# A change to a kernel

A Trainium2 kernel in Tile. Each change is traced through the code before it is run; then its result is given, and at the end why.

## The inputs

From the reference program:

~~~python
D_MODEL = 2048
BATCH = 1
SEQ = 256
DEPTH = 1
HEAD_DIM = 128
N_HEADS = 4
BRANCH_WIDTH = N_HEADS * HEAD_DIM
N_BRANCHES = 4
DIFF_DIM = HEAD_DIM // 2
IDX_HEADS = 16
IDX_DIM = 64
TOPK_MAX = 256
DILATED_CONFIGS = ((128, 1), (512, 4), (2048, 16))
N_BUCKETS = 32
MAX_DISTANCE = 2048
BLOCK_Q = 128
RMS_EPS = 1e-6
N_BIAS_HEADS = 3 * N_HEADS
QKV_COLS = 3 * BRANCH_WIDTH
IN_SIZES = (N_BRANCHES * BRANCH_WIDTH, N_BRANCHES * D_MODEL, QKV_COLS, IDX_HEADS * IDX_DIM,
            IDX_DIM, IDX_HEADS, QKV_COLS, N_HEADS, QKV_COLS, QKV_COLS)
IN_OFFSETS = tuple(int(o) for o in np.cumsum(IN_SIZES)[:-1])
N_IN = int(sum(IN_SIZES))
kernel_name = 'hybrid_dsa_fox_diff_dilated_gated'
_drawn_inputs = setup_inputs
def setup_inputs(seed: int = 0) -> dict:
    key = jax.random.key(seed)
    ks = jax.random.split(key, 13)
    def nrm(k, shape, scale):
        return scale * jax.random.normal(k, shape, jnp.float32)
    return {
        'x': nrm(ks[0], (BATCH, SEQ, D_MODEL), 1.0),
        'norm_w': 1.0 + nrm(ks[1], (DEPTH, D_MODEL), 0.05),
        'w_in': nrm(ks[2], (DEPTH, D_MODEL, N_IN), D_MODEL ** -0.5),
        'fox_b_f': 4.0 + nrm(ks[3], (DEPTH, N_HEADS), 1.0),
        'diff_lq1': nrm(ks[4], (DEPTH, DIFF_DIM), 0.1),
        'diff_lk1': nrm(ks[5], (DEPTH, DIFF_DIM), 0.1),
        'diff_lq2': nrm(ks[6], (DEPTH, DIFF_DIM), 0.1),
        'diff_lk2': nrm(ks[7], (DEPTH, DIFF_DIM), 0.1),
        'diff_subln_w': 1.0 + nrm(ks[8], (DEPTH, HEAD_DIM), 0.05),
        'w_branch': nrm(ks[9], (DEPTH, N_BRANCHES, BRANCH_WIDTH, D_MODEL), BRANCH_WIDTH ** -0.5),
        'w_out': nrm(ks[10], (DEPTH, D_MODEL, D_MODEL), D_MODEL ** -0.5),
        'rel_bias': nrm(ks[11], (N_BUCKETS, N_BIAS_HEADS), 0.5),
        'final_norm_w': 1.0 + nrm(ks[12], (D_MODEL,), 0.05),
    }
def setup_inputs(seed=0):
    import zlib
    import numpy as np
    out = dict(_drawn_inputs(seed))
    spreads = {}
    factors = {'diff_lk1': 7.163, 'diff_lq2': 7.573, 'diff_lk2': 2.886, 'diff_subln_w': 4.313}
    for name, (base, spread) in spreads.items():
        noise = np.random.default_rng([zlib.crc32(name.encode()), seed]).standard_normal(out[name].shape)
        drawn = base * np.exp(spread * noise) if base else spread * noise
        out[name] = jnp.asarray(drawn.astype(out[name].dtype))
    for name, factor in factors.items():
        out[name] = (out[name] * factor).astype(out[name].dtype)
    return out
~~~

## The kernel

This version passes the check below. Parts that the changes do not touch are left out, as marked.

~~~python
import math
from collections import deque
from contextlib import ExitStack
import numpy as np
import concourse.bass as bass
import concourse.tile as tile
from concourse import mybir
from concourse.masks import make_identity
from concourse._compat import with_exitstack
F32 = mybir.dt.float32
F32R = mybir.dt.float32r
AF = mybir.ActivationFunctionType
ALU = mybir.AluOpType
P = 128
S = 256
D = 2048
KC = D // P
NH = 4
IH = 16
NB = 4
EPS = 1e-6
LAMBDA_INIT = 0.8 - 0.6 * math.exp(-0.0)
NEG = -1.0e30
FILL = -1.0e37
# ... lines 25 to 33 stand in the diff
SIZES = (2048, 8192, 1536, 1024, 64, 16, 1536, 4, 1536, 1536)
OFFS = [0]
for _s in SIZES:
    OFFS.append(OFFS[-1] + _s)
(O_Z, O_G, O_DSA, O_IQ, O_IK, O_IW, O_FOX, O_FF, O_DIFF, O_DIL) = OFFS[:10]
NBUCKETS = 32
VLEN = 383
# ... lines 41 to 44 left out
def shape_constants():
    oh = np.zeros((NBUCKETS + 2, VLEN), np.float32)
    for i in range(VLEN):
# ... lines 48 to 52 left out
        mult = int(d <= 128) + int(d % 4 == 0) + int(d % 16 == 0)
        oh[NBUCKETS + 1, i] = math.log(mult) if mult else NEG
# ... lines 55 to 59 left out
class Raw:
    def __init__(self, slot, src, k0, nk, c0, n):
        self.slot, self.src, self.k0, self.nk, self.c0, self.n = slot, src, k0, nk, c0, n
        self.tile = self.then = None
class Unit:
    def __init__(self, raw, mm, post=(), need=(), start=(), pre=(), frees=None, loads=None):
        self.raw, self.k0, self.nk, self.n = raw, raw.k0, raw.nk, raw.n
        self.mm, self.post = mm, list(post)
        self.need, self.start, self.pre = list(need), list(start), list(pre)
# ... lines 69 to 75 stand in the diff
    def lo(self, k):
# ... lines 77 to 83 stand in the diff
    nc = tc.nc
    x = x[0]
    w_in = w_in[0]
    w_out = w_out[0]
    w_branch = w_branch[0]
    out = out[0]
    const = ctx.enter_context(tc.tile_pool(name="const", bufs=1))
    big = ctx.enter_context(tc.tile_pool(name="big", bufs=1))
    wp = ctx.enter_context(tc.tile_pool(name="wp", bufs=3))
    pm = ctx.enter_context(tc.tile_pool(name="pm", bufs=1, space=bass.MemoryType.PSUM))
    pa = ctx.enter_context(tc.tile_pool(name="pa", bufs=4, space=bass.MemoryType.PSUM))
    dram = ctx.enter_context(tc.tile_pool(name="dram", bufs=1, space=bass.MemoryType.DRAM))
    actx = ExitStack()
    at = actx.enter_context(tc.tile_pool(name="at", bufs=1))
# ... lines 98 to 100 left out
    def main_ps(name):
        i = banks.popleft()
        ps = pm.tile([P, 512], F32, name=name, tag=f"pm{i}")
        bank_of[id(ps)] = (i, ps)
        return ps
    def done(*tiles):
        for ps in tiles:
            if id(ps) in bank_of:
                banks.append(bank_of.pop(id(ps))[0])
    def att_ps(name):
        return pa.tile([P, 512], F32, name=name, tag="pa")
    waiting = [deque() for _ in range(SLOTS)]
    def load(r, parts=1, part=None):
        if not part:
            r.tile = wp.tile([P, 2048], F32, name="raw", tag=f"raw{r.slot}", bufs=1)
        step = r.nk // parts
        for i in range(0, r.nk, step) if part is None else (part * step,):
            dst = r.tile[:, i * r.n:(i + step) * r.n].rearrange("p (k n) -> p k n", k=step)
            rows = slice((r.k0 + i) * P, (r.k0 + i + step) * P)
            pieces = r.c0 if isinstance(r.c0, tuple) else ((r.c0, r.n),)
            o = 0
            for c, n in pieces:
                with nc.allow_non_contiguous_dma(reason="a few narrow columns"):
                    nc.sync.dma_start(dst[:, :, o:o + n],
                                      r.src[rows, c:c + n].rearrange("(k p) n -> p k n", p=P))
                o += n
        if r.then:
            r.then()
    def free(raws):
        for r in raws:
            if waiting[r.slot]:
                load(waiting[r.slot].popleft())
    def plus(to, of, op=ALU.add):
        nc.vector.tensor_tensor(to.tile, of.tile, to.tile, op=op)
    def plus_dram(to, of):
# ... lines 136 to 160 stand in the diff
    ones = const.tile([P, P], F32, name="ones")
    nc.vector.memset(ones, 1.0)
    ident = const.tile([P, P], F32, name="ident")
    make_identity(nc, ident)
    mhalf = const.tile([P, 4], F32, name="mhalf")
    nc.gpsimd.memset(mhalf, -0.5)
    tri = const.tile([P, P], F32, name="tri")
    nc.gpsimd.affine_select(out=tri, in_=ones, compare_op=ALU.is_ge, fill=0.0, base=0,
                            pattern=[[1, P]], channel_multiplier=-1)
    def row_bcast(name, src, n):
        t_ = const.tile([P, n], F32, name=name)
        nc.gpsimd.dma_start(t_, bass.AP(tensor=src.tensor, offset=src.offset, ap=[[0, P], [1, n]]))
        return t_
    oh_sb = at.tile([34, VLEN], F32, name="oh_sb", tag="rel", bufs=2)
    nc.gpsimd.dma_start(oh_sb, oh)
    co_sb = const.tile([34, 13], F32, name="co_sb")
    nc.gpsimd.dma_start(co_sb, co)
    nc.gpsimd.dma_start(co_sb[0:32, 0:12], rel_bias)
    bf_sb = row_bcast("bf_sb", fox_b_f, 4)
    lam_in = at.tile([P, 4, 64], F32, name="lam_in", tag="t256", bufs=4)
    for i, s_ in enumerate((lq1, lk1, lq2, lk2)):
        nc.gpsimd.dma_start(lam_in[:, i], bass.AP(tensor=s_.tensor, offset=s_.offset,
                                                  ap=[[0, P], [1, 64]]))
# ... lines 184 to 190 stand in the diff
        nc.sync.dma_start(xs[:, :, sl], x[:, sl].rearrange("(t p) d -> p t d", p=P))
    def prep_x(i):
        tps = {}
        for c in (2 * i, 2 * i + 1):
            tps[c] = att_ps("tp")
            for t in range(2):
                nc.tensor.transpose(tps[c][:, t * P:(t + 1) * P], xs[:, t, c * P:(c + 1) * P], ident)
        for c, tp in tps.items():
            src = tp[:, :S]
            nc.scalar.activation(hT[:, c, 0], src, AF.Copy, scale=nwT[:, c:c + 1])
            nc.vector.scalar_tensor_tensor(hT[:, c, 1], src, nwT[:, c:c + 1],
                                           hT[:, c, 0].bitcast(F32),
                                           op0=ALU.mult, op1=ALU.subtract)
    ssq = const.tile([P, 2], F32, name="ssq")
    rst = const.tile([P, 2], F32, name="rst")
    rst8 = const.tile([P, 2], F32, name="rst8")
    rsth = const.tile([P, 2], F32, name="rsth")
# ... lines 208 to 215 left out
        nc.gpsimd.tensor_scalar(rst8, rst, 0.125, None, op0=ALU.mult)
        nc.gpsimd.tensor_scalar(rsth, rst, HSCALE, None, op0=ALU.mult)
# ... lines 218 to 229 left out
    V = {}
    def toeplitz(dst, h, n):
        nc.gpsimd.dma_start(dst, bass.AP(tensor=vdr.tensor, offset=vdr.offset + h * VLEN,
                                         ap=[[1, P], [VLEN, n], [1, S]]))
# ... lines 234 to 258 left out
    def tok_units(src, c0, act, slots, evict, name, need=(), start=()):
        st = {}
        units = []
        nk = 4 * len(slots)
        for i, slot in enumerate(slots):
            def mm(u, h, k0=4 * i):
                if k0 + h == 0:
                    st["ps"] = [main_ps(name) for _ in range(2)]
# ... lines 267 to 273 left out
    def tok_mm(ps, u, h, act, k0, nk, t, cols=slice(None)):
# ... lines 275 to 278 left out
    def three(ps, act, u, k, first, last, cols=slice(None), on=False):
# ... lines 280 to 283 left out
    def T_hi(ps, u, k0, j, k, m=P):
# ... lines 285 to 287 left out
    def T_lo(ps, u, k0, j, k, m=P):
        nc.tensor.matmul(ps[:m, :S], u.lo(k)[:, j * P:j * P + m], hT[:, k0 + k, 0],
                         start=False, stop=k0 + k == KC - 1)
    def T_units(c0, evict, name, slots, ps_of=main_ps):
        st = {}
        units = []
        for k0 in range(0, KC, 4):
            def mm(u, h, between=None, k0=k0):
                if k0 + h == 0:
                    st["ps"] = [ps_of(name) for _ in range(4)]
                ps = st["ps"]
                for f in (T_hi, T_lo):
                    for k in (2 * h, 2 * h + 1):
                        for j in range(4):
                            f(ps[j], u, k0, j, k)
                        if between is not None:
                            between()
                            between = None
            units.append(Unit(Raw(slots[k0 // 4], w_in, k0, 4, c0, 512), mm))
        units[-1].post += [lambda: evict(st["ps"]), lambda: done(*st["ps"])]
        return units
    def add_halves(dst, ps, scale=None, m=P):
        tmp = at.tile([P, S], F32, name="halves", tag="t256", bufs=4)
        if scale is None:
            nc.scalar.activation(tmp[:m], ps[:m, S:], AF.Copy)
            nc.vector.tensor_tensor(dst, ps[:m, :S], tmp[:m], op=ALU.add)
        else:
# ... lines 315 to 349 stand in the diff
        def plain(k0, two):
            def mm(u, h):
                for t, bank in enumerate(two):
                    new = bank not in st
                    if new:
                        st[bank] = main_ps(name)
                    act = whole(t, k0)
                    for k in (2 * h, 2 * h + 1):
# ... lines 358 to 400 stand in the diff
            self.d1, self.d2 = self.dst()
            nc.scalar.activation(self.d2[:, 0], ps, AF.Copy, scale=self.s2[:, 0:1])
        def u2(self, ps):
            d = self.d2[:, 0]
            nc.vector.scalar_tensor_tensor(d, ps, self.s2[:, 0:1], d, op0=ALU.mult,
                                           op1=ALU.subtract)
        def u3(self, ps):
            nc.scalar.activation(self.d2[:, 1], ps, AF.Copy, scale=self.s2[:, 1:2])
        def c12(self, ps):
            d = self.d2[:, 0]
            nc.vector.scalar_tensor_tensor(d, ps, self.s2[:, 0:1], d, op0=ALU.mult,
                                           op1=ALU.subtract)
        def c22(self, ps):
            d = self.d2[:, 1]
            nc.vector.scalar_tensor_tensor(d, ps, self.s2[:, 1:2], d, op0=ALU.mult,
                                           op1=ALU.subtract)
        def c11(self, ps):
            d = self.d1[:, 0]
            nc.vector.scalar_tensor_tensor(d, ps, self.s1[:, 0:1], d, op0=ALU.mult, op1=ALU.add)
        def c21(self, ps):
            nc.scalar.activation(self.d1[:, 1], ps, AF.Copy, scale=self.s1[:, 1:2])
    class Gate(Tok):
        def c12(self, ps):
            super().c12(ps)
            nc.scalar.activation(self.d2[:, 0], self.d2[:, 0], AF.Sigmoid)
        def c22(self, ps):
            super().c22(ps)
            nc.scalar.activation(self.d2[:, 1], self.d2[:, 1], AF.Sigmoid)
        def c11(self, ps):
            super().c11(ps)
            nc.scalar.activation(self.d1[:, 0], self.d1[:, 0], AF.Sigmoid)
# ... lines 432 to 449 stand in the diff
            for j in range(0, 4, 2):
                tp = att_ps("turn")
                for i in range(2):
                    for t in range(2):
                        nc.tensor.transpose(tp[:, i * S + t * P:i * S + (t + 1) * P],
                                            src[:, t, (j + i) * P:(j + i + 1) * P], ident)
                nc.scalar.activation(dst[:, j0 + j:j0 + j + 2],
                                     tp.rearrange("p (i s) -> p i s", i=2), AF.Copy)
                yield
        def qk_thread():
            V["qk"] = at.tile([P, 8, S], F32, name="qk", tag="qk")
            q_, k_ = V["q_"], V["k_"]
            yield from turn(q_, V["qk"], 0)
            yield from turn(k_, V["qk"], 4)
        def z_thread():
            z_ = V["z_"]
            sg = big.tile([P, 2, 512], F32, name="sg", tag="g", bufs=4)
            nc.scalar.activation(sg, z_, AF.Sigmoid)
            nc.vector.tensor_tensor(z_, z_, sg, op=ALU.mult)
            yield
# ... lines 470 to 482 stand in the diff
    wi = at.tile([P, 2, IH], F32, name="wi")
    fl = at.tile([P, 2, 4], F32, name="fl")
    cumc = at.tile([P, 2, 4], F32, name="cumc")
    ncum = at.tile([4, S], F32, name="ncum")
    ncd = dram.tile([4, S], F32, name="ncd")
    msT = at.tile([P, S], F32, name="msT", tag="t256", bufs=4)
    def misc_mm(u, h):
        if h == 0:
            u.ps = main_ps("ps_misc")
# ... lines 492 to 494 left out
    def misc_thread():
        nc.vector.tensor_tensor(kiT, msT[0:64], rrow[0:64], op=ALU.mult)
        for half in (slice(0, 64), slice(64, 128)):
            nc.scalar.activation(ki_hi[half], kiT, AF.Copy)
# ... lines 499 to 532 left out
    def fox_thread():
        ncb = big.tile([P, 4, S], F32, name="ncb", tag="g", bufs=4)
        nc.gpsimd.dma_start(ncb, bass.AP(tensor=ncd.tensor, offset=ncd.offset,
# ... lines 536 to 538 left out
        for h in range(NH):
            yield
            for t in range(2):
                nc.vector.scalar_tensor_tensor(fox_bias(t, h), ncb[:, h, :(t + 1) * P],
                                               cumc[:, t, h:h + 1], mask[:, BR[t]],
                                               op0=ALU.add, op1=ALU.add)
    def ev_misc(u):
        add_halves(msT[:84], u.ps, m=84)
        done(u.ps)
    V["qi"] = {}
    def ev_iq(ps, i):
        qf = big.tile([P, 4, S], F32, name="qf", tag="y")
        for j in range(4):
            add_halves(qf[:, j], ps[j])
        active.append(("", stack_thread(qf, i)))
    def stack_thread(qf, i):
        for e in range(2):
            yield
            st = V["qi"][i, e] = big.tile([P, 4, S], F32R, name="qi", tag="g", bufs=4)
            own, other = slice(64 * e, 64 * e + 64), slice(64 - 64 * e, 128 - 64 * e)
            nc.scalar.activation(st[own], qf[own], AF.Copy)
            nc.vector.tensor_tensor(st[other], qf[own], st[own].bitcast(F32), op=ALU.subtract)
    selb = [at.tile([P, S], F32, name=f"sc{t}") for t in range(2)]
    def index_thread(t):
        yield
        n = (t + 1) * P
        sc = selb[t]
        qi = V["qi"]
        for j2 in range(4):
            for e in range(2):
                ps = att_ps("ps_ix")
# ... lines 570 to 597 left out
    SL = (slice(0, 128), slice(128, 384))
    BR = (slice(127, None, -1), slice(None, None, -1))
    def logits(ps, h, lo_p, hi_p):
        qk = V["qk"]
# ... lines 602 to 604 left out
    def softmax(ps, bias_of):
# ... lines 606 to 608 left out
        for t in range(2):
            b1, b2 = bias_of(t)
            src = ps[:, SL[t]]
            if b2 is not None:
                nc.vector.tensor_tensor(lg[:, SL[t]], src, b2, op=ALU.add)
                src = lg[:, SL[t]]
# ... lines 615 to 646 left out
        for _ in range(2 * h):
            yield
        ps = att_ps("lps")
# ... lines 650 to 668 left out
    def diff_thread(b, h):
        if h == 0:
            V["yT"] = big.tile([P, 4, 2, S], F32R, name="yT", tag="y")
        for _ in range(2 * h):
# ... lines 673 to 697 left out
        on = at.tile([P, S], F32, name="on", tag="t256", bufs=4)
# ... lines 699 to 705 left out
        for t in range(2):
            nc.vector.tensor_scalar(on[:, t * P:(t + 1) * P], o[:, t * P:(t + 1) * P],
                                    ms[:, t:t + 1], 1.0 - LAMBDA_INIT,
                                    op0=ALU.mult, op1=ALU.mult)
        yield
        yield
        ot = att_ps("otd")
        for t in range(2):
            nc.tensor.transpose(ot[:, t * P:(t + 1) * P], on[:, t * P:(t + 1) * P], ident)
        yield from put_y(h, ot[:, :S], scale=sub_sb[:, 0:1])
    V["g"] = {}
    def gate_units(b, i):
        def dst():
            for n in (2 * i, 2 * i + 1):
# ... lines 720 to 774 stand in the diff
        nc.vector.tensor_tensor(xf[:, t, sl], ps, xf[:, t, sl], op=ALU.add)
        sq = V["mg"].tile([P, 512], F32, name="sq", tag="sq", bufs=2)
        nc.scalar.activation(sq[:, :n], xf[:, t, sl], AF.Square, accum_out=fs[:, t, i:i + 1])
        if scale:
            nc.gpsimd.tensor_tensor(xf[:, t, sl], xf[:, t, sl], fw[:, sl], op=ALU.mult)
    def partial(t):
        part = V["mg"].tile([P, 1], F32, name="part", tag="part", bufs=2)
        nc.vector.reduce_sum(part, V["fs"][:, t, :3 + t], axis=mybir.AxisListType.X)
        nc.vector.tensor_scalar(part, part, 1.0 / D, EPS, op0=ALU.mult, op1=ALU.add)
        return part
    def final(t, n, part):
        xf, fs, fw = V["xf"], V["fs"], V["fw"]
        rs = V["mg"].tile([P, 1], F32, name="rs", tag="rs", bufs=2)
        nc.vector.tensor_scalar(rs, fs[:, t, 3 + t:4 + t], 1.0 / D, part[:, 0:1],
                                op0=ALU.mult, op1=ALU.add)
        nc.gpsimd.tensor_tensor(rs, rs, mhalf[:, 0:1], op=ALU.pow)
        cuts = [0, 512, 1024, 1536, D] if n == 512 else [0, 256, 896, 1408, D]
        for i in range(4):
            sl = slice(cuts[i], cuts[i + 1])
            if i == 3:
# ... lines 795 to 797 left out
                end = slice(D - n, D)
                nc.vector.scalar_tensor_tensor(xf[:, t, end], xf[:, t, end], rs, fw[:, end],
                                               op0=ALU.mult, op1=ALU.mult)
            elif i == 1:
                nc.scalar.activation(xf[:, t, sl], xf[:, t, sl], AF.Copy, scale=rs)
            else:
                nc.vector.tensor_scalar(xf[:, t, sl], xf[:, t, sl], rs, None, op0=ALU.mult)
            nc.sync.dma_start(out[t * P:(t + 1) * P, sl], xf[:, t, sl])
    def m_act(k):
        return V["mT"][:, k, 0], V["mT"][:, k, 1]
    class Out:
        def add(self, ps, t, c, op=ALU.add):
            d = V["xf"][:, t, c * 512:(c + 1) * 512]
            if op is ALU.add:
                nc.vector.tensor_tensor(d, d, ps, op=op)
            else:
                nc.vector.tensor_tensor(d, d, ps, op=ALU.subtract)
        def p1(self, ps):
# ... lines 816 to 821 stand in the diff
            self.add(ps, 1, 1, ALU.subtract)
        def c12(self, ps):
            out_col(ps, 0, 512, 512, 1)
        def c22(self, ps):
            out_col(ps, 1, 512, 512, 1)
        def c11(self, ps):
# ... lines 828 to 835 stand in the diff
                for t in range(2):
                    out_col(ps[t], t, n * 512, 512, n)
            return tok_units(w_out, n * 512, m_act, slots, ev, "ps_o")
        st = []
        def mm(u, h):
            if u.k0 + h == 0:
                V["ps"] = [main_ps("ps_o") for _ in range(3)]
            tok_mm(V["ps"][0], u, h, m_act, u.k0, KC, 0)
            if h:
                st.append(u)
            if len(st) == 4:
                part = partial(0)
                out_col(V["ps"][0], 0, 1536, 512, 3, scale=False)
                final(0, 512, part)
                for i in range(2):
                    for v_ in st:
                        for h_ in range(2):
                            tok_mm(V["ps"][1 + i][:, :S], v_, h_, m_act, v_.k0, KC, 1,
                                   slice(i * S, (i + 1) * S))
                    if i == 1:
                        part = partial(1)
                    out_col(V["ps"][1 + i][:, :S], 1, 1536 + i * S, S, 3 + i, scale=i == 0)
                final(1, S, part)
        units = [Unit(Raw(slots[i], w_out, 4 * i, 4, n * 512, 512), mm) for i in range(4)]
        units[-1].keep = True
        return units
    def att_threads(b, fn):
        return [(f"att{b}", (lambda h=h: fn(b, h))) for h in range(NH)]
    misc = Unit(Raw(3, w_in, 0, KC, ((O_IK, 80), (O_FF, 4)), 84), misc_mm,
                start=[("index", misc_thread), ("const", const_thread)])
    misc.post.append(lambda: ev_misc(misc))
# ... lines 867 to 873 stand in the diff
        units += qkvz_units(b, off, scale, att_threads(b, fn))
        for i in range(2):
            units += gate_units(b, i)
        for n in range(4):
            units += branch_units(b, n)
        if b == 0:
            units[-1].start.append(("fox", fox_thread))
        elif b < 3:
# ... lines 882 to 891 stand in the diff
            nc.tensor.matmul(warm[:, :P], ones, ones, start=True, stop=True)
    load_x(0)
    load(units[0].raw, 4, 0)
    load(units[0].raw, 4, 1)
    load_x(1)
    load(units[0].raw, 2, 1)
    for p_ in range(2, 8):
        load_x(p_)
        load(units[p_ // 2].raw, 2, p_ % 2)
    for u in units[4:]:
# ... lines 902 to 907 stand in the diff
    nc.vector.tensor_copy(nwT, nwp[:, :16])
    prep_x(0)
    split(units[0], 0, parts=2, part=0)
    split(units[0], 0, parts=2, part=1)
    spin(WARM2)
    active = []
    def begin(u):
        for s_ in u.start:
            name, f = s_ if isinstance(s_, tuple) else ("", s_)
            active.append((name, f()))
    def run_threads(only=None):
        for item in list(active):
# ... lines 920 to 925 left out
    for p_ in range(2 * RAMP):
# ... lines 927 to 929 left out
        q_ = p_ + 1
        def ahead():
            if q_ == 1:
                prep_x(1)
            split(units[q_ // 2], q_ % 2)
        if p_ == 0:
            units[0].mm(units[0], 0, between=ahead)
        else:
            ahead()
            units[i].mm(units[i], p_ % 2)
        if p_ % 2:
            for f in units[i].post:
# ... lines 942 to 969 stand in the diff
        since += u.cost
        if since >= PACE:
            since = 0
            run_threads()
        begin(u)
    while active:
        run_threads()
    actx.close()
_INS = ['x', 'norm_w', 'w_in', 'fox_b_f', 'diff_lq1', 'diff_lk1', 'diff_lq2', 'diff_lk2',
        'diff_subln_w', 'w_branch', 'w_out', 'rel_bias', 'final_norm_w']
def kernel(**inputs):
    import concourse.bacc as _bacc
    from concourse.bass_utils import run_bass_kernel_spmd as _run
# ... lines 983 to 987 left out
    for name, a in given:
        a = np.ascontiguousarray(a)
        arrays[f"in_{name}_dram"] = a
        args.append(nc.dram_tensor(f"in_{name}_dram", a.shape, mybir.dt.from_np(a.dtype),
                                   kind="ExternalInput").ap())
    args.append(nc.dram_tensor("out_0_dram", (1, S, D), F32, kind="ExternalOutput").ap())
# ... lines 994 to 997 left out
~~~

## The check

Each version is built for the chip and then run in the instruction-level simulator with its race detector on. The run must end, and the outputs must be finite and agree with the reference within bounds. A version can fail by a data race, a semaphore race, a deadlock, NaN or inf, wrong values, a read of memory that it has not written, or a refusal by the build. The simulator fills memory that was never written with NaN and refuses most reads of bytes that still belong to an earlier tile. Tile gives a tile its slot at its first write; tiles of one tag take their slots in the order in which the code first writes them, while other ready work may be reordered; a deadlock over slots is found when the kernel is built.

## Change 1, to the kernel above

~~~diff
--- before.py
+++ after.py
@@ -25,9 +25,10 @@
 MARK = -3.0e38
 TOPK = 64
 HSCALE = P ** -0.5
-HALVES = 6
+HI = 8
+LO = 6
 PACE = 20
-SLOTS = 5
+SLOTS = 6
 WARM = 6
 WARM2 = 4
 RAMP = 6
@@ -69,7 +70,7 @@
         self.after = []
         self.frees = [raw] if frees is None else list(frees)
         self.loads = [raw] if loads is None else list(loads)
-        self.parts = [None, None]
+        self.parts = [[None, None], [None, None]]
         self.cost = 24
     def hi(self, k):
         return self.part(k, 0)
@@ -77,7 +78,7 @@
         return self.part(k, 1)
     def part(self, k, i):
         half = self.nk // 2
-        return self.parts[k // half][i][:, k % half * self.n:(k % half + 1) * self.n]
+        return self.parts[i][k // half][:, k % half * self.n:(k % half + 1) * self.n]
 @with_exitstack
 def body(ctx: ExitStack, tc, x, norm_w, w_in, fox_b_f, lq1, lk1, lq2, lk2, subln_w,
          w_branch, w_out, rel_bias, final_w, oh, co, out):
@@ -136,25 +137,38 @@
         nc.gpsimd.dma_start(to.tile.rearrange("p (k n) -> p k n", k=of.nk),
                             of.src[of.k0 * P:(of.k0 + of.nk) * P, of.c0:of.c0 + of.n]
                             .rearrange("(k p) n -> p k n", p=P), accum_op=ALU.add)
-    def split(u, h, hi=None, lo=None, parts=1, part=None):
+    def split_hi(u, h, kept=None, parts=1, part=None):
         n_ = u.nk // 2 * u.n
         if not part:
-            if hi is None:
-                hi = wp.tile([P, 1024], F32R, name="whi", tag="whi", bufs=HALVES)
-                lo = wp.tile([P, 1024], F32R, name="wlo", tag="wlo", bufs=HALVES)
-            u.parts[h] = (hi[:, :n_], lo[:, :n_])
-        hi, lo = u.parts[h]
+            if kept is None:
+                u.parts[0][h] = wp.tile([P, 1024], F32R, name="whi", tag="whi", bufs=HI)[:, :n_]
+            else:
+                u.parts[0][h] = kept[:, 2 * h, :n_]
         raw = u.raw.tile[:, h * n_:(h + 1) * n_]
         step = n_ // parts
         for i in range(parts) if part is None else (part,):
             s_ = slice(i * step, (i + 1) * step)
-            nc.scalar.activation(hi[:, s_], raw[:, s_], AF.Copy)
-            nc.vector.tensor_tensor(lo[:, s_], raw[:, s_], hi[:, s_].bitcast(F32),
-                                    op=ALU.subtract)
+            nc.scalar.activation(u.parts[0][h][:, s_], raw[:, s_], AF.Copy)
+    def split_lo(u, h, kept=None, parts=1, part=None):
+        n_ = u.nk // 2 * u.n
+        if not part:
+            if kept is None:
+                u.parts[1][h] = wp.tile([P, 1024], F32R, name="wlo", tag="wlo", bufs=LO)[:, :n_]
+            else:
+                u.parts[1][h] = kept[:, 2 * h + 1, :n_]
+        raw = u.raw.tile[:, h * n_:(h + 1) * n_]
+        step = n_ // parts
+        for i in range(parts) if part is None else (part,):
+            s_ = slice(i * step, (i + 1) * step)
+            nc.vector.tensor_tensor(u.parts[1][h][:, s_], raw[:, s_],
+                                    u.parts[0][h][:, s_].bitcast(F32), op=ALU.subtract)
         if h == 1:
             for f in u.after:
                 f()
             free(u.frees)
+    def split(u, h, parts=1, part=None):
+        split_hi(u, h, None, parts, part)
+        split_lo(u, h, None, parts, part)
     nw = const.tile([16, P], F32, name="nw")
     nc.scalar.dma_start(nw, norm_w.rearrange("o (c p) -> (o c) p", p=P))
     nc.scalar.preload_act_table_set("sigmoid_and_others")
@@ -184,7 +198,7 @@
     sub_sb = const.tile([P, 1], F32, name="sub_sb")
     nc.gpsimd.dma_start(sub_sb, subln_w.rearrange("o p -> p o"))
     hT = big.tile([P, KC, 2, S], F32R, name="hT", tag="r1")
-    xs = big.tile([P, 2, D], F32, name="xs", tag="m")
+    xs = big.tile([P, 2, D], F32, name="xs", tag="sf")
     nwT = const.tile([P, 16], F32, name="nwT")
     def load_x(i):
         sl = slice(i * 256, (i + 1) * 256)
@@ -315,35 +329,38 @@
             nc.scalar.activation(tmp[:m], ps[:m, S:], AF.Copy, scale=scale)
             nc.vector.scalar_tensor_tensor(dst, ps[:m, :S], scale, tmp[:m],
                                            op0=ALU.mult, op1=ALU.add)
-    def act_forms(T, pool, tag):
+    def act_forms(T, k0, room):
         V["sf"] = big.tile([P, 2, 8, 2, P], F32R, name="sf", tag="sf")
-        a = pool.tile([P, 2, 8, P], F32, name="asum", tag=tag)
-        for t in range(2):
-            c = T[:, 0:8, :, t * P:(t + 1) * P].bitcast(F32)
-            nc.vector.tensor_tensor(a[:, t], c[:, :, 0], c[:, :, 1], op=ALU.add)
-        yield
-        a11, a12, a21, a22 = a[:, 0, 0:4], a[:, 0, 4:8], a[:, 1, 0:4], a[:, 1, 4:8]
+        a = room()
+        for t in range(2):
+            c = T[:, k0:k0 + 8, :, t * P:(t + 1) * P].bitcast(F32)
+            nc.vector.tensor_tensor(a[t], c[:, :, 0], c[:, :, 1], op=ALU.add)
+        yield
+        a11, a12, a21, a22 = a[0][:, 0:4], a[0][:, 4:8], a[1][:, 0:4], a[1][:, 4:8]
         nc.vector.tensor_tensor(a22, a21, a22, op=ALU.subtract)
         nc.vector.tensor_tensor(a21, a11, a21, op=ALU.subtract)
         nc.vector.tensor_tensor(a11, a22, a11, op=ALU.subtract)
         nc.vector.tensor_tensor(a12, a11, a12, op=ALU.add)
         for t in range(2):
-            nc.scalar.activation(V["sf"][:, t, :, 0], a[:, t], AF.Copy)
-            nc.vector.tensor_tensor(V["sf"][:, t, :, 1], a[:, t],
+            nc.scalar.activation(V["sf"][:, t, :, 0], a[t], AF.Copy)
+            nc.vector.tensor_tensor(V["sf"][:, t, :, 1], a[t],
                                     V["sf"][:, t, :, 0].bitcast(F32), op=ALU.subtract)
-    def seven(src, c1, c2, base, ev, name, need=((), (), (), ()), start=()):
+    def seven(src, c1, c2, base, ev, name, need={}, start=(), late=False):
         st = {}
-        B11, B12 = Raw(0, src, 0, 4, c1, 512), Raw(1, src, 0, 4, c2, 512)
-        B21, B22 = Raw(3, src, 4, 4, c1, 512), Raw(2, src, 4, 4, c2, 512)
+        s0, p0 = (8, 0) if late else (0, 8)
+        B11, B12 = Raw(0, src, s0, 4, c1, 512), Raw(1, src, s0, 4, c2, 512)
+        B21, B22 = Raw(3, src, s0 + 4, 4, c1, 512), Raw(2, src, s0 + 4, 4, c2, 512)
         def whole(half, k0):
             t = slice(half * P, (half + 1) * P)
             return lambda k: (base()[:, k0 + k, 0, t], base()[:, k0 + k, 1, t])
+        def product_ps(bank):
+            return att_ps(name) if bank == "V" else main_ps(name)
         def form(half, k0):
             return lambda k: (V["sf"][:, half, k0 + k, 0], V["sf"][:, half, k0 + k, 1])
         def product(bank, act, first=False):
             def mm(u, h):
                 if first and h == 0:
-                    st[bank] = main_ps(name)
+                    st[bank] = product_ps(bank)
                 for k in (2 * h, 2 * h + 1):
                     three(st[bank], act(k), u, k, first and k == 0, k == 3, on=True)
             return mm
@@ -358,43 +375,45 @@
                         three(st[bank], act(k), u, k, new and k == 2 * h, k == 3, on=True)
             return mm
         def c(k0, c0, two):
-            return Unit(Raw(4, src, k0, 4, c0, 512), plain(k0, two))
+            return Unit(Raw(4 + k0 // 4 % 2, src, k0, 4, c0, 512), plain(k0, two))
         def read(f, bank, last=False):
             def g():
                 f(st[bank])
                 if last:
                     done(st[bank])
             return g
-        u5 = Unit(B12, product("W", form(1, 4), True), loads=[B12, B11, B22, B21], frees=[],
-                  post=[read(ev.p5, "W")], need=need[0])
-        u1 = Unit(B11, product("Y", whole(0, 0), True), loads=[], frees=[],
-                  post=[read(ev.p1, "Y")])
-        u3 = Unit(B22, product("Z", form(0, 4), True), loads=[], frees=[])
-        c2a = c(8, c2, "ZW")
-        c2a.need += need[1]
-        u6 = Unit(B12, product("Y", form(0, 0)), loads=[], frees=[], post=[read(ev.u2, "Y")])
-        c2b = c(12, c2, "ZW")
-        c2b.need += need[2]
+        def unit(what, raw, mm, post=(), frees=(), loads=(), pre=()):
+            u = Unit(raw, mm, frees=frees, loads=loads, post=post, pre=pre, need=need.get(what, ()))
+            u.cost = 12
+            return u
+        u5 = unit("P5", B12, product("V" if late else "W", form(1, 4), True),
+                  [read(ev.p5, "V" if late else "W")], loads=[B12, B11, B22, B21],
+                  pre=[lambda: plus(B12, B11)])
+        u1 = unit("P1", B11, product("Y", whole(0, s0), True), [read(ev.p1, "Y")])
+        u3 = unit("P3", B22, product("Z", form(0, 4), not late))
+        u6 = unit("P6", B12, product("Y", form(0, 0)), [read(ev.u2, "Y")],
+                  pre=[lambda: plus(B12, B22), lambda: free([B22])])
+        u7 = unit("P7", B11, product("Y", form(1, 0)), [read(ev.u3, "Y")], frees=[B11],
+                  pre=[lambda: plus(B11, B12, ALU.subtract)])
+        u2 = unit("P2", B21, product("X", whole(0, s0 + 4), True))
+        u2.after += [lambda: plus(B21, B12)] + ([] if late else [lambda: free([B12])])
+        u4 = unit("P4", B21, product("Y", whole(1, s0 + 4)), frees=[B21])
+        c2a, c2b = c(p0, c2, "ZW"), c(p0 + 4, c2, "ZW")
+        c1a, c1b = c(p0, c1, "XY"), c(p0 + 4, c1, "XY")
+        c2a.need += need.get("c2a", ())
+        c1b.need += need.get("c1b", ())
+        c1b.post += [read(ev.c11, "X", True), read(ev.c21, "Y", True)]
+        c1b.start += start
+        if late:
+            u6.after += [lambda: free([B12])]
+            u7.post += [read(ev.c12, "Z", True), read(ev.c22, "W", True)]
+            return [c2a, c2b, u1, u5, u3, u2, u6, u7, c1a, u4, c1b]
         c2b.post += [read(ev.c12, "Z", True)]
-        u7 = Unit(B11, product("Y", form(1, 0)), loads=[], post=[read(ev.u3, "Y")])
-        u2 = Unit(B21, product("X", whole(0, 4), True), loads=[], frees=[],
-                  post=[read(ev.c22, "W", True)])
-        c1a = c(8, c1, "XY")
-        u4 = Unit(B21, product("Y", whole(1, 4)), loads=[])
-        u4.pre += [lambda: plus(B21, B12), lambda: free([B12])]
-        c1b = c(12, c1, "XY")
-        c1b.post += [read(ev.c11, "X", True), read(ev.c21, "Y", True), ev.end]
-        c1b.start += start
-        c1b.need += need[3]
-        u5.pre += [lambda: plus(B12, B11)]
-        u6.pre += [lambda: plus(B12, B22), lambda: free([B22])]
-        u7.pre += [lambda: plus(B11, B12, ALU.subtract)]
-        for u in (u1, u5, u3, u6, u7, u2, u4):
-            u.cost = 12
+        u2.post += [read(ev.c22, "W", True)]
         return [u5, u1, u3, c2a, u6, c2b, u7, u2, c1a, u4, c1b]
     class Tok:
-        def __init__(self, dst, s1, s2, end):
-            self.dst, self.s1, self.s2, self.end = dst, s1, s2, end
+        def __init__(self, dst, s1, s2):
+            self.dst, self.s1, self.s2 = dst, s1, s2
         def p1(self, ps):
             nc.scalar.activation(self.d1[:, 0], ps, AF.Copy, scale=self.s1[:, 0:1])
         def p5(self, ps):
@@ -432,18 +451,17 @@
         def c21(self, ps):
             nc.scalar.activation(self.d1[:, 1], ps, AF.Sigmoid, scale=self.s1[:, 1:2])
     def qkvz_units(b, off, scale, start):
-        def two(names):
+        def tok():
+            return big.tile([P, 2, 512], F32, name="tok", tag="g", bufs=4)
+        def dst_qk():
             if b == 0:
-                if "tok" not in V:
-                    V["tok"] = big.tile([P, 4, 2, 512], F32, name="tok", tag="m")
-                return V["tok"][:, names == "zv"], V["tok"][:, 2 + (names == "zv")]
-            return [big.tile([P, 2, 512], F32, name="tok", tag="g", bufs=4) for _ in range(2)]
-        def dst_qk():
-            V["q_"], V["k_"] = d = two("qk")
-            return d
+                both = big.tile([P, 2, 2, 512], F32, name="tok2", tag="y")
+                V["q_"], V["k_"] = both[:, 0], both[:, 1]
+            else:
+                V["q_"], V["k_"] = tok(), tok()
+            return V["q_"], V["k_"]
         def dst_zv():
-            V["z_"] = two("zv")[0] if b == 0 else big.tile([P, 2, 512], F32, name="tok", tag="g",
-                                                           bufs=4)
+            V["z_"] = tok()
             V["v"] = at.tile([P, 2, 512], F32, name="v", tag="v")
             return V["z_"], V["v"]
         def turn(src, dst, j0):
@@ -470,13 +488,11 @@
             yield
             V["sz"] = at.tile([P, 4, S], F32, name="sz", tag="sz")
             yield from turn(z_, V["sz"], 0)
-        def end():
-            pass
         sc = rsth if scale == HSCALE else rst8
-        return (seven(w_in, off, off + 512, lambda: hT, Tok(dst_qk, sc, rst, end), "ps_qk",
-                      need=(["forms"], [], [], []), start=[("qk", qk_thread)])
-                + seven(w_in, O_Z + b * 512, off + 1024, lambda: hT, Tok(dst_zv, rst, rst, end),
-                        "ps_zv", need=([], [], [], ["qk", "index", "fox", "const"]), start=[z_thread] + start))
+        return (seven(w_in, off, off + 512, lambda: hT, Tok(dst_qk, sc, rst), "ps_qk",
+                      need={"P5": ["forms"]}, start=[("qk", qk_thread)])
+                + seven(w_in, O_Z + b * 512, off + 1024, lambda: hT, Tok(dst_zv, rst, rst),
+                        "ps_zv", need={"c1b": ["qk", "index", "fox", "const"]}, start=[z_thread] + start))
     ki_hi = at.tile([P, S], F32R, name="ki_hi")
     ki_lo = at.tile([P, S], F32R, name="ki_lo")
     kiT = at.tile([64, S], F32, name="kiT", tag="t256", bufs=4)
@@ -720,55 +736,64 @@
                 V["g"][n] = big.tile([P, 2, 512], F32, name="g", tag="g", bufs=4)
             return V["g"][2 * i], V["g"][2 * i + 1]
         c = O_G + b * D + 2 * i * 512
-        return seven(w_in, c, c + 512, lambda: hT, Gate(dst, rst, rst, lambda: None), "ps_g")
+        return seven(w_in, c, c + 512, lambda: hT, Gate(dst, rst, rst), "ps_g")
+    md = [dram.tile([P, 1024], F32, name=f"md{n}") for n in range(4)]
+    def load_m(n):
+        V["m"][n] = V["mg"].tile([P, 1024], F32, name="mp", tag="mp", bufs=2)
+        nc.gpsimd.dma_start(V["m"][n], md[n])
+    V["m"] = {}
     def merge_thread(n):
-        if n != 1:
-            yield
         if n == 0:
             V["mT"] = big.tile([P, KC, 2, S], F32R, name="mT", tag="r1")
         mT = V["mT"]
-        m = V["m"]
+        g = V["g"][n]
+        gf = g.rearrange("p t c -> p (t c)")
+        nc.vector.tensor_tensor(gf, gf, V["m"][n], op=ALU.add)
+        if n < 2:
+            load_m(n + 2)
+        yield
         for i2 in range(2):
-            if i2 and n > 1:
-                yield
             tp = att_ps("mtp2")
             for i in range(2):
                 for t in range(2):
                     nc.tensor.transpose(tp[:, i * S + t * P:i * S + (t + 1) * P],
-                                        m[:, n, t, (2 * i2 + i) * P:(2 * i2 + i + 1) * P], ident)
+                                        g[:, t, (2 * i2 + i) * P:(2 * i2 + i + 1) * P], ident)
             c = 4 * n + 2 * i2
             src = tp.rearrange("p (i s) -> p i s", i=2)
             nc.scalar.activation(mT[:, c:c + 2, 0], src, AF.Copy)
             nc.vector.tensor_tensor(mT[:, c:c + 2, 1], src, mT[:, c:c + 2, 0].bitcast(F32),
                                     op=ALU.subtract)
-        if n == 1:
-            yield from act_forms(mT, V["mg"], "asum")
+        if n == 3:
+            yield
+            yield from act_forms(mT, 8, lambda: [
+                big.tile([P, 8, P], F32, name="asum", tag="g", bufs=4) for _ in range(2)])
     def branch_units(b, n):
         def ev(ps):
-            if b == 0 and n == 0:
-                V["m"] = big.tile([P, 4, 2, 512], F32, name="m", tag="m")
-            m, g = V["m"], V["g"][n]
+            g = V["g"][n]
             for t in range(2):
-                if b == 0:
-                    nc.vector.tensor_tensor(m[:, n, t], ps[t], g[:, t], op=ALU.mult)
-                else:
-                    nc.vector.tensor_tensor(g[:, t], ps[t], g[:, t], op=ALU.mult)
-                    nc.vector.tensor_tensor(m[:, n, t], m[:, n, t], g[:, t], op=ALU.add)
+                nc.vector.tensor_tensor(g[:, t], ps[t], g[:, t], op=ALU.mult)
+            if b < 3:
+                nc.gpsimd.dma_start(md[n], g.rearrange("p t c -> p (t c)"),
+                                    accum_op=ALU.add if b else ALU.bypass)
+            elif n == 0:
+                for i in range(2):
+                    load_m(i)
         return tok_units(w_branch[b], n * 512, lambda k: (V["yT"][:, k, 0], V["yT"][:, k, 1]),
-                         (0, 2, 4, 3)[n:n + 1], ev,
+                         (0, 2, 4, 5)[n:n + 1], ev,
                          "ps_b", need=[f"att{b}"] if n == 0 else [],
                          start=[(f"merge{n}", lambda: merge_thread(n))] if b == 3 else [])
     def open_final():
         actx.close()
         mg = ctx.enter_context(tc.tile_pool(name="mg", bufs=1))
         V["mg"] = mg
-        xf = V["xf"] = mg.tile([P, 2, D], F32, name="xf")
-        for t in range(2):
-            nc.gpsimd.dma_start(xf[:, t], x[t * P:(t + 1) * P])
-        fw = V["fw"] = mg.tile([P, D], F32, name="fw")
-        nc.gpsimd.dma_start(fw, bass.AP(tensor=final_w.tensor, offset=final_w.offset,
-                                        ap=[[0, P], [1, D]]))
+        V["xf"] = mg.tile([P, 2, D], F32, name="xf")
+        V["fw"] = mg.tile([P, D], F32, name="fw")
         V["fs"] = mg.tile([P, 2, 5], F32, name="fs")
+    def load_final():
+        for t in range(2):
+            nc.gpsimd.dma_start(V["xf"][:, t], x[t * P:(t + 1) * P])
+        nc.gpsimd.dma_start(V["fw"], bass.AP(tensor=final_w.tensor, offset=final_w.offset,
+                                             ap=[[0, P], [1, D]]))
     def out_col(ps, t, c0, n, i, scale=True):
         xf, fw, fs = V["xf"], V["fw"], V["fs"]
         sl = slice(c0, c0 + n)
@@ -816,6 +841,7 @@
             self.add(ps, 0, 0)
         def p5(self, ps):
             self.add(ps, 0, 1)
+            self.add(ps, 1, 1)
         def u2(self, ps):
             self.add(ps, 0, 1, ALU.subtract)
         def u3(self, ps):
@@ -828,8 +854,6 @@
             out_col(ps, 0, 0, 512, 0)
         def c21(self, ps):
             out_col(ps, 1, 0, 512, 0)
-        def end(self):
-            pass
     def out_units(n, slots):
         if n == 2:
             def ev(ps):
@@ -867,7 +891,11 @@
     units = T_units(O_IQ, lambda ps: ev_iq(ps, 0), "ps_iq", (0, 1, 2, 3))
     units[3].start += [rms_thread]
     units += T_units(O_IQ + 512, lambda ps: ev_iq(ps, 1), "ps_iq", (4, 0, 1, 2), ps_of=att_ps)
-    units[4].start += [("forms", lambda: act_forms(hT, at, "qk"))]
+    def room_h():
+        a = at.tile([P, 2, 8, P], F32, name="asum", tag="qk")
+        return a[:, 0], a[:, 1]
+    units[4].start += [("forms", lambda: act_forms(
+        hT, 0, room_h))]
     units += [misc]
     for b, off, scale, fn in ((0, O_DSA, HSCALE, head_thread), (1, O_FOX, HSCALE, head_thread),
                               (2, O_DIFF, 0.125, diff_thread), (3, O_DIL, HSCALE, head_thread)):
@@ -882,10 +910,11 @@
             units[-1].post.append(lambda b=b: new_bias(4 * b))
     last_gate = len(units) - 5
     units[last_gate + 1].post.insert(0, open_final)
-    units += seven(w_out, 0, 512, lambda: V["mT"], Out(), "ps_o",
-                   need=(["merge0", "merge1"], ["merge2"], ["merge3"], []))
-    units += out_units(2, (0, 2, 1, 4))
-    units += out_units(3, (3, 0, 2, 1))
+    units[last_gate + 1].post.append(load_final)
+    units += seven(w_out, 0, 512, lambda: V["mT"], Out(), "ps_o", late=True,
+                   need={"c2a": ["merge0", "merge1"], "P1": ["merge2"], "P5": ["merge3"]})
+    units += out_units(2, (4, 5, 0, 2))
+    units += out_units(3, (1, 3, 4, 5))
     warm = att_ps("warm")
     def spin(n):
         for _ in range(n):
@@ -902,6 +931,7 @@
         for r in u.loads:
             waiting[r.slot].append(r)
     load(waiting[4].popleft())
+    load(waiting[5].popleft())
     spin(WARM)
     nwp = att_ps("nwp")
     nc.tensor.transpose(nwp[:, :16], nw, ident[:16, :16])
@@ -942,28 +972,35 @@
                 f()
             run_threads()
             begin(units[i])
-    def half(q):
+    def kept(u):
+        if not getattr(u, "keep", False):
+            return None
+        if "kept" not in V:
+            V["kept"] = big.tile([P, 4, 1024], F32R, name="kept", tag="sf")
+        return V["kept"]
+    def high(q):
         i, h = divmod(q, 2)
-        if i >= len(units):
-            return
-        if getattr(units[i], "keep", False):
-            if h == 0:
-                V["kept"] = big.tile([P, 4, 1024], F32R, name="kept", tag="m")
-            split(units[i], h, V["kept"][:, 2 * h], V["kept"][:, 2 * h + 1])
-        else:
-            split(units[i], h)
+        if i < len(units):
+            split_hi(units[i], h, kept(units[i]))
         if h and i + 2 < len(units):
             for f in units[i + 2].pre:
                 f()
-    for q in range(2 * RAMP + 1, 2 * RAMP + HALVES - 1):
-        half(q)
+    def low(q):
+        i, h = divmod(q, 2)
+        if i < len(units):
+            split_lo(units[i], h, kept(units[i]))
+    for q in range(2 * RAMP + 1, 2 * RAMP + HI - 1):
+        high(q)
+        if q < 2 * RAMP + LO - 1:
+            low(q)
     since = 0
     for i in range(RAMP, len(units)):
         u = units[i]
         while any(a[0] in u.need for a in active):
             run_threads(u.need)
         for h in range(2):
-            half(2 * i + h + HALVES - 1)
+            low(2 * i + h + LO - 1)
+            high(2 * i + h + HI - 1)
             u.mm(u, h)
         for f in u.post:
             f()
~~~

### Trace

1. Hunks in order.
 - Constants: HI=8, LO=6, SLOTS=6. `parts` is indexed [hi/lo][half].
 - `split` becomes `split_hi` (ScalarE, tag whi) and `split_lo` (VectorE, tag wlo, runs `after` and `free`).
 - `xs` moves from tag m to sf.
 - `act_forms` takes k0 and a room function. `seven` gains `late`, a bank "V" from pa, raw slots 4 and 5, and new orders.
 - `Tok` loses `end`. For b=0, q/k go to tag y and z to tag g.
 - Branch sums move to DRAM tiles md0..3, read back through mp (bufs 2). `merge_thread` adds into g.
 - `open_final` and `load_final` are separated. `Out.p5` adds to two blocks. Slots of the out units change.
 - The main loop runs `low(2i+h+5)` then `high(2i+h+7)`.

2. Space. One more raw slot is 2048*4 = 8 KiB and two more whi are 8 KiB. Tag m, [P,4,2,512], 16 KiB, is gone. sf, xs and kept are 16 KiB each in one tag. tok2 is 8 KiB, like yT. mp is 2*4 KiB where the old asum took 8 KiB. Net growth is zero.

3. Prologue. With RAMP=6 the ramp ends with split of q=12. The prologue does high 13..18 and low 13..16. At i=6, h=0 come low(17), high(19), then mm(12). Live hi halves are 12..19 = 8 and lo halves 12..17 = 6, exactly HI and LO. The next trip, low(18) and high(20), reuses what mm(12) read. The counts fit.

4. Does an in-place `plus` hit a raw tile still to be split? Pre of unit j+2 runs at high(2j+1), when lows up to 2j-1 are done, so units through j-1 are finished. Early order: u5 0, u1 1, u3 2, c2a 3, u6 4, c2b 5, u7 6, u2 7, c1a 8, u4 9, c1b 10.
 - u6 pre comes at u3's high; it writes B12, whose user u5 (0) is finished.
 - u7 pre comes at u6's high; it writes B11, whose user u1 (1) is finished. u6's later low only reads B12, which this leaves alone.
 - `u2.after` comes at low(15); it writes B21. u4's first high is q=18, after high(17).
 Each write falls between the correct readers.

5. u6 pre also does `free([B22])` while u3's low of B22 is still to come. The load makes a new raw2 tile with bufs=1, written in the code before that low. Is B22 overwritten? `u.raw.tile` of u3 still names the old tile, and the release of a tile depends on all its accessors, so the DMA waits for that low. The low needs only u3's hi and a wlo slot freed by matmuls six halves back; neither depends on the new load. It costs a delay, with no cycle.

6. Late order: c2a 0, c2b 1, u1 2, u5 3, u3 4, u2 5, u6 6, u7 7, c1a 8, u4 9, c1b 10. u5 pre is at c2b's high with B11 unmodified. u6 pre at high(9) has low(7) done, so u5 is finished. u7 pre at high(11) follows u1's low. `u2.after` at low(11) comes after high(11) and uses the final B12; low(13) of u6 frees B12. u4's high is q=18. All ordered.

7. Are raw tiles loaded when first read? After branches in slots 0, 2, 4, 5, the next u5 pre runs at high of branch 2, when branch 1 is finished: slot 0 is reloaded, and slot 1 was freed by the earlier `u2.after`. Late c2a (slot 4): its first high follows low of branch 3 half 0, so branch 2 is freed. c2b (slot 5) follows branch 3's second low. out 2's second unit (slot 5) is highed after low(22), and c1b's last low is 21. First seven: slot 1 is freed at low(13), and its u5 pre is at high(15). Slot 5's first load is `load(waiting[5].popleft())`. No tile is None.

8. Late algebra and banks. The products with `whole(0, s0)`, `whole(0, s0 + 4)` and `whole(1, s0 + 4)` use chunks 8..15, and `act_forms(mT, 8, ...)` builds sf from those. In the early form W holds P5 plus the c2 terms. Late, P5 is in V, so block (1,1) lacks it, and `self.add(ps, 1, 1)` in p5 restores it. c12 and c22 run after u2 and u3 in u7's post. The four main letters are as before; V takes a pa bank, and `done` is never called on it.

9. DRAM sums. b=0 writes md[n] with bypass, b=1,2 add on the gpsimd queue; the Trainium skill's DMA page puts accumulation there, and warns that accumulates to the same bytes need completion waits. md is a Tile DRAM tile, so successive writes get those dependencies. b=3 reads md through load_m in ev, after open_final (inserted at post index 0) made mg. merge0 and merge1 issue loads 2 and 3 after their adds, so mp's two slots rotate, and merge2/3 follow them in the active list. xf is loaded by `load_final` before p1.

10. Tag g, four slots. For b=0 the qi tiles fill all four, and z's first write at P5 of zv may wait for index matmuls whose code comes later ("index" is needed only at c1b). Is that a cycle? W's later accumulation waits for the p5 read, but the index work uses qi, ki and pa tiles; the pa users up to c1b are index and the q/k turns, fed by the finished qk seven. Ready index matmuls may be reordered ahead, unless left-out lines fix the order on their engine. Stack threads have several runs during the eleven qk units, it seems, so qi is first written before z. The index body is partly left out. In merge3, the two asum tiles need g0 and g1, last read by merge0 and merge1 transposes.

11. Tag sf: xs must be released before the first sf write; its readers, prep_x and possibly rms work partly left out, need nothing printed from sf. kept takes sf at the high of the last unit, after the late forms are read. The final pass holds three units' halves, 6 lo and 6 hi, plus kept: it fits. Tag y order is qf, qf, tok2, yT, with dst_qk called first in p5.

12. Weighing. No printed line gives wrong values, an unwritten read or a surplus byte. The riskiest access is the raw2 load issued before u3's low; it is closed by release on all accessors, with z's g slot next, closed by index not depending on zv. A slot deadlock is the main residual. The forecast is a pass.

Verdict before the run: it passes the check (chance of passing: 74 in 100).

### Result

The version deadlocked.

~~~text
DeadlockException: Deadlock detected!
Tile tok2_753 (needed by I-754, InstActivation from kernel.py::421) is waiting for a slot of tag 'y' of pool 'big' (bufs=1); all of that tag's slots are held by qf_666.
Tile raw_824 (needed by I-825, InstDMACopy from kernel.py::125) is waiting for a slot of tag 'raw5' of pool 'wp' (bufs=1); all of that tag's slots are held by raw_155.
If the tiles on a line above must be live at the same time, raise bufs= for their tag or give some of them another tag.
  line 1031, in kernel: with tile.TileContext(nc) as tc:
~~~

## Trying a fix

I-754 (line 421) is the ScalarE write in `p5`: `tok2_753` waits for `y`, held by `qf_666`, the second `qf`. Its `stack_thread` joins `active` in unit 7's post. The run after unit 7 reaches the first `yield`, the run after `misc` reads half `e=0`. Unit 9, P5, then writes `tok2`, ahead of the `e=1` read, itself ScalarE work. The `raw5` line likely follows: ScalarE splits behind I-754 hold up the lows that release `raw_155`. Moving q/k from `m` to `y` set it off. All `qf` reads must precede P5; a named need supplies that and keeps the new layout. The same slip: z, now in `g`, is written at zv's P1, while all four `qi` await index work drained only at `c1b`.

~~~diff
--- before.py
+++ after.py
@@ -491,7 +491,8 @@
         sc = rsth if scale == HSCALE else rst8
         return (seven(w_in, off, off + 512, lambda: hT, Tok(dst_qk, sc, rst), "ps_qk",
-                      need={"P5": ["forms"]}, start=[("qk", qk_thread)])
+                      need={"P5": ["forms", "stack"]}, start=[("qk", qk_thread)])
                 + seven(w_in, O_Z + b * 512, off + 1024, lambda: hT, Tok(dst_zv, rst, rst),
-                        "ps_zv", need={"c1b": ["qk", "index", "fox", "const"]}, start=[z_thread] + start))
+                        "ps_zv", need={"P1": ["index", "const"],
+                                       "c1b": ["qk", "index", "fox", "const"]}, start=[z_thread] + start))
     ki_hi = at.tile([P, S], F32R, name="ki_hi")
     ki_lo = at.tile([P, S], F32R, name="ki_lo")
@@ -567,5 +568,5 @@
         for j in range(4):
             add_halves(qf[:, j], ps[j])
-        active.append(("", stack_thread(qf, i)))
+        active.append(("stack", stack_thread(qf, i)))
     def stack_thread(qf, i):
         for e in range(2):
~~~

With `stack` drained before P5, both reads of the second `qf` stand ahead of `tok2`, and the four `qi` tiles of the two `qf` tiles find four `g` slots. With `index` drained before zv's P1, `qi` can leave before z asks. Draining `const` beside it keeps their relative order, since index may use what it builds. No tile is added, so space is unchanged. The risks are left-out lines of those threads and later faults in the final phase; a pass is somewhat more likely than not. Chance of passing: 66 in 100.

The patched version passed the check.

The two hunks were run together. The `stack` hunk removes the wait of `tok2` that the message names, and the deadlock is gone; the patched version was not run on a chip. The zv P1 hunk was not tested alone and guesses at left-out index lines. "The same slip" is not shown: before zv's P1, `run_threads()` also gives index six paced turns in the qk units, and left-out lines decide how many reads of `qi` those turns cover. That hunk adds more order than shown necessary.

## Why change 1 failed

By Tile's rule, as step 5 states it, a tile's release depends on all its accessors, so with one slot a new tile's first write waits even for reads written behind it. Reordering of ready work on an engine is not allowed here: a line left out of the print opens `tc.manual_schedule()` around the whole body, under which each engine issues its instructions in the order written. Before the change q and k used another tag, so nothing after the two `qf` tiles competed for theirs this early.

On a chip. The build stops while the instructions are being ordered, so no program exists and nothing reaches a chip.

The trace in hindsight. Step 11 left out what decides: "Tag y order is qf, qf, tok2, yT, with dst_qk called first in p5." That lists the first writes rightly, but it does not place the last read of the second `qf`. Step 10 came close: "Stack threads have several runs during the eleven qk units." For `tok2` that is the warning, since the count gives the second `stack_thread` one run there, not several, and it comes after P5.

The printed code gave the count: the post that starts the thread, a `yield` before each half, the unit costs against `PACE = 20`, and a need that left the thread unnamed. That one `run_threads()` call moves each thread on by one `yield` is inferred, since the rest of its body is left out; the message agrees with it.

Step 10 also leaned on ready work being reordered ahead. It misplaced "z's first write at P5 of zv": there `p5` writes `self.d2`, which `dst_zv` makes `v`, and z is first written by `p1`. The counts in steps 2 and 3 hold.

To carry over. When a tile moves to another tag, find the last use of the tile whose slot it takes, not only that tile's first write; with bufs=1 that is the tag's previous tile. If a paced generator emits that use, count its turns up to the new tile's first write. A use written behind that write needs a check that it can run without it, the order on its engine included.
